# A change to a kernel

A Trainium2 kernel in Tile. Each change is traced through the code before it is run; then its result is given, and at the end why.

## The inputs

From the reference program:

~~~python
D_MODEL = 1024
BATCH = 1
SEQ = 1024
DEPTH = 2
N_MIXERS = 2
N_ATTN_LAYERS = (DEPTH + 1) // 2
N_HGRN_LAYERS = DEPTH // 2
ATTN_HEAD_DIM = 64
ATTN_HEADS = D_MODEL // ATTN_HEAD_DIM
DILATED_PATTERNS = ((128, 1), (512, 4), (2048, 16))
N_GROUPS = len(DILATED_PATTERNS)
ROPE_THETA = 10000.0
HGRN_EXPAND = 128
HGRN_HEADS = D_MODEL // HGRN_EXPAND
HGRN_DK = HGRN_EXPAND
HGRN_DV = D_MODEL // HGRN_HEADS
HGRN_CHUNK = 64
D_FF = 4 * D_MODEL
LN_EPS = 1e-5
RMS_EPS = 1e-6
DEEPNORM_ALPHA = (2 * DEPTH) ** 0.25
DEEPNORM_BETA = (8 * DEPTH) ** -0.25
kernel_name = 'hybrid_dilated_attn_hgrn2_deepnorm'
F32 = jnp.float32
_drawn_inputs = setup_inputs
def setup_inputs(seed: int = 0) -> dict:
    key = jax.random.key(seed)
    ks = jax.random.split(key, 13)
    d_attn_in = N_GROUPS * 3 * ATTN_HEADS * ATTN_HEAD_DIM
    d_attn_out = ATTN_HEADS * ATTN_HEAD_DIM
    d_hgrn_in = 2 * HGRN_HEADS * HGRN_DK + HGRN_HEADS * HGRN_DV
    d_hgrn_out = HGRN_HEADS * HGRN_DV
    nrm = lambda k, shape, scale: jax.random.normal(k, shape, F32) * scale
    return {
        'x': nrm(ks[0], (BATCH, SEQ, D_MODEL), 1.0),
        'attn_w_in': nrm(ks[1], (N_ATTN_LAYERS, D_MODEL, d_attn_in), D_MODEL ** -0.5),
        'attn_w_out': nrm(ks[2], (N_ATTN_LAYERS, d_attn_out, D_MODEL), d_attn_out ** -0.5 * DEEPNORM_BETA),
        'hgrn_w_in': nrm(ks[3], (N_HGRN_LAYERS, D_MODEL, d_hgrn_in), D_MODEL ** -0.5),
        'hgrn_w_out': nrm(ks[4], (N_HGRN_LAYERS, d_hgrn_out, D_MODEL), d_hgrn_out ** -0.5 * DEEPNORM_BETA),
        'hgrn_norm_g': 1.0 + nrm(ks[5], (N_HGRN_LAYERS, d_hgrn_out), 0.02),
        'lb_logits': nrm(ks[6], (DEPTH, HGRN_HEADS * HGRN_DK), 0.1),
        'ln_mix_g': 1.0 + nrm(ks[7], (DEPTH, D_MODEL), 0.02),
        'ln_mix_b': nrm(ks[8], (DEPTH, D_MODEL), 0.02),
        'ln_ffn_g': 1.0 + nrm(ks[9], (DEPTH, D_MODEL), 0.02),
        'ln_ffn_b': nrm(ks[10], (DEPTH, D_MODEL), 0.02),
        'ffn_w_up': nrm(ks[11], (DEPTH, D_MODEL, D_FF), D_MODEL ** -0.5),
        'ffn_w_down': nrm(ks[12], (DEPTH, D_FF, D_MODEL), D_FF ** -0.5 * DEEPNORM_BETA),
    }
def setup_inputs(seed=0):
    import zlib
    import numpy as np
    out = dict(_drawn_inputs(seed))
    spreads = {}
    factors = {'hgrn_norm_g': 60.239, 'lb_logits': 8.0}
    for name, (base, spread) in spreads.items():
        noise = np.random.default_rng([zlib.crc32(name.encode()), seed]).standard_normal(out[name].shape)
        drawn = base * np.exp(spread * noise) if base else spread * noise
        out[name] = __import__('jax').numpy.asarray(drawn.astype(out[name].dtype))
    for name, factor in factors.items():
        out[name] = (out[name] * factor).astype(out[name].dtype)
    return out
~~~

## The kernel

This version passes the check below. Parts that the changes do not touch are left out, as marked.

~~~python
import math
from contextlib import ExitStack
import concourse.bass as bass
import concourse.tile as tile
from concourse import mybir
from concourse.masks import make_identity
from concourse._compat import with_exitstack
F32 = mybir.dt.float32
F32R = mybir.dt.float32r
U8 = mybir.dt.uint8
AF = mybir.ActivationFunctionType
ALU = mybir.AluOpType
AX = mybir.AxisListType
P = 128
D = 1024
S = 1024
NK = D // P
HD = 64
NPAIR = 8
DIL = (1, 4, 16)
GORD = (2, 1, 0)
NG = 3
FF = 4096
NFF = FF // P
ALPHA = 4 ** 0.25
LN_EPS = 1e-5
RMS_EPS = 1e-6
CH = 64
NCH = S // CH
NSLOT = 50
NPRE = 2
PREA = 3
SPILL = (6, 5)
NKA = (6, 7)
EARLY = (2, 0)
NAHEAD = 8
NSTAY = 4
LATE = 2
LOADUP = 6
SPLITUP = 3
HOLD = 5
LOADDN = 8
SPLITDN = 2
SPLIT3 = 4
SHIFT = 4
LOADW = 8
SPLITW = 5
UNIT0 = 3
KEEP = {9: 2, 11: 3, 13: 4, 15: 5, 18: 6}
RESIDENT = 2
MIX = ((20, 21, 21, 24, 25, 30, 31, 32, 33, 33, 34, 35, 35, 36),
       (30, 31, 33, 34, 35, 37, 38, 39, 41, 41, 42, 42, 42, 43))
STATS = ((12, 13, 15), (21, 22, 24))
ROPES = ((-5, -3, -3, -1, 1, 2), (5, 7, 7, 9, 11, 11))
ROPES0 = ((-5, -2, -1, 2), (-4, 0, 1, 4))
OFFS = ((1, 3, 5, 7, 9, 11), (10, 12, 14, 16, 18, 20))
@with_exitstack
def trunk_kernel(
    ctx: ExitStack,
    tc: tile.TileContext,
    x: bass.AP,
    xT: bass.AP,
    w_attn: bass.AP,
    w_attn_out: bass.AP,
    w_hgrn: bass.AP,
    w_hgrn_out: bass.AP,
    hgrn_g: bass.AP,
    lb_logits: bass.AP,
    ln_mix_g: bass.AP,
    ln_mix_b: bass.AP,
    ln_ffn_g: bass.AP,
    ln_ffn_b: bass.AP,
    w_up: bass.AP,
    w_down: bass.AP,
    cos_t: bass.AP,
    sin_t: bass.AP,
    masks: bass.AP,
    cmask: bass.AP,
    smask: bass.AP,
    bsel: bass.AP,
    out: bass.AP,
):
    nc = tc.nc
    cp = ctx.enter_context(tc.tile_pool(name="cp", bufs=1))
    up = ctx.enter_context(tc.tile_pool(name="up", bufs=NSLOT))
    wp = ctx.enter_context(tc.tile_pool(name="wp", bufs=3))
    sp = ctx.enter_context(tc.tile_pool(name="sp", bufs=4))
    ps = ctx.enter_context(tc.tile_pool(name="ps", bufs=1, space=bass.MemoryType.PSUM))
    dp = ctx.enter_context(tc.tile_pool(name="dp", bufs=1, space=bass.MemoryType.DRAM))
    def U(name, dt=F32):
        return up.tile([P, 1024], dt, name=name, tag="u")
    def bank(tag, name):
        return ps.tile([P, 512], F32, name=name, tag=tag, bufs={"mm": 3, "s": 2, "pt": 2, "o": 1}[tag])
    def small(shape, name, bufs=4, dt=F32):
        return sp.tile(shape, dt, name=name, tag=name, bufs=bufs)
    act = nc.scalar.activation
    class in_order:
        def __init__(self, engines):
            self.engines = engines
        def __enter__(self):
            self.first = len(nc.cur_bb.bb.instructions)
        def __exit__(self, *_):
            before = {}
            for i in list(nc.cur_bb.bb.instructions)[self.first:]:
                if i.engine in self.engines:
                    if i.engine in before:
                        tc.add_manual_dep(i, before[i.engine], mybir.DependencyInfo(
                            mybir.DependencyClass.NoSync, mybir.DependencyReason.DATA), reason="in_order")
                    before[i.engine] = i.name
    nc.scalar.preload_act_table_set("natural_log_exp_and_others")
    ident = cp.tile([P, P], F32, name="ident")
    make_identity(nc, ident)
    eps_ln = cp.tile([P, 1], F32, name="eps_ln")
    nc.gpsimd.memset(eps_ln, LN_EPS)
    eps_rms = cp.tile([P, 1], F32, name="eps_rms")
    nc.gpsimd.memset(eps_rms, RMS_EPS)
    one = cp.tile([P, 1], F32, name="one")
    nc.gpsimd.memset(one, 1.0)
    def split(raw, hi, lo):
        act(hi, raw, AF.Copy)
        nc.vector.tensor_sub(lo, raw, hi.bitcast(F32))
    def w_load(ap, name):
        raw = U(name + "r")
        nc.sync.dma_start(raw, ap)
        hi = U(name + "h", F32R)
        lo = U(name + "l", F32R)
        split(raw, hi, lo)
        return hi, lo
    class XT:
        def __init__(self, name):
            self.hi = [U(name + "h", F32R) for _ in range(NK // 2)]
            self.lo = [U(name + "l", F32R) for _ in range(NK // 2)]
        def h(self, k, c=slice(0, 512)):
            return self.hi[k // 2][:, (k % 2) * 512 + c.start:(k % 2) * 512 + c.stop]
        def l(self, k, c=slice(0, 512)):
            return self.lo[k // 2][:, (k % 2) * 512 + c.start:(k % 2) * 512 + c.stop]
    def new_xT(half, name):
        return XT(name)
    def proj(w, xs):
        wh = w[0].rearrange("p (k c) -> p k c", c=P)
        wl = w[1].rearrange("p (k c) -> p k c", c=P)
        o = bank("mm", "pmm")
        for k in range(NK):
            nc.tensor.matmul(o, wh[:, k], xs.h(k), start=k == 0, stop=False)
            nc.tensor.matmul(o, wh[:, k], xs.l(k), start=False, stop=False)
            nc.tensor.matmul(o, wl[:, k], xs.h(k), start=False, stop=k == NK - 1)
        return o
    def rows(ps_t, a, w, t, dm, ks, start, stop):
        n = len(ks)
        for i, k in enumerate(ks):
            ah, al = a[k]
            wh, wl = w[k][:2]
            c = slice(dm * 512, dm * 512 + 512)
            nc.tensor.matmul(ps_t, ah(t), wh[:, c], start=start and i == 0, stop=False)
            nc.tensor.matmul(ps_t, ah(t), wl[:, c], start=False, stop=False)
            nc.tensor.matmul(ps_t, al(t), wh[:, c], start=False, stop=stop and i == n - 1)
    def bcast_rows(ap, name):
        t = U(name)
        nc.sync.dma_start(t, ap.rearrange("(o d) -> o d", o=1).broadcast_to([P, D]))
        return t
    def ln_math(z, gB, bB, store=None):
        st = small([P, 2, 6], "lnst")
        for i in range(2):
            nc.vector.bn_stats(st[:, i], z[:, i * 512:(i + 1) * 512])
        mv = small([P, 2], "lnmv")
        nc.vector.bn_aggr(mv, st)
        nc.vector.scalar_tensor_tensor(z, z, mv[:, 0:1], gB, op0=ALU.subtract, op1=ALU.mult)
        w = small([P, 4], "lnw")
        act(w[:, 0:1], mv[:, 1:2], AF.Ln, bias=eps_ln)
        act(w[:, 1:2], w[:, 0:1], AF.Exp, scale=-0.5)
        r = w[:, 1:2]
        nc.vector.tensor_scalar(w[:, 2:3], mv[:, 1:2], LN_EPS, r, op0=ALU.add, op1=ALU.mult)
        nc.vector.tensor_scalar(w[:, 2:3], w[:, 2:3], r, -0.5, op0=ALU.mult, op1=ALU.mult)
        nc.vector.tensor_scalar(w[:, 3:4], w[:, 2:3], 1.5, r, op0=ALU.add, op1=ALU.mult)
        if store is not None:
            for i in range(2):
                c = slice(i * 512, i * 512 + 512)
                nc.vector.scalar_tensor_tensor(z[:, c], z[:, c], w[:, 3:4], bB[:, c], op0=ALU.mult, op1=ALU.add)
                nc.sync.dma_start(store[:, c], z[:, c])
            return
        act(z, z, AF.Copy, scale=w[:, 3:4])
        nc.gpsimd.tensor_add(z, z, bB)
    def z_tr(z):
        out_ = []
        for j in range(2):
            pt = bank("pt", "lnpt")
            for i in range(4):
                k = j * 4 + i
                nc.tensor.transpose(pt[:, i * P:(i + 1) * P], z[:, k * P:(k + 1) * P], ident)
            out_.append(pt)
        return out_
    def put(his, los, src, c, eng=None):
        src = src.rearrange("p (k c) -> p k c", c=P)
        for i in range(2):
            hi = his[i].rearrange("p (k c) -> p k c", c=512)[:, :, c]
            lo = los[i].rearrange("p (k c) -> p k c", c=512)[:, :, c]
            act(hi, src[:, 2 * i:2 * i + 2], AF.Copy)
            (eng or nc.vector).tensor_sub(lo, src[:, 2 * i:2 * i + 2], hi.bitcast(F32))
    def ln_tr(t, z, xs):
        x_ = xs[t // 4]
        c = slice((t % 4) * P, (t % 4) * P + P)
        for j, pt in enumerate(z_tr(z)):
            put(x_.hi[2 * j:2 * j + 2], x_.lo[2 * j:2 * j + 2], pt, c)
    class Fast:
        def __init__(self, name):
            self.name, self.parts, self.raw, self.seen = name, {}, {}, []
        def tiles(self, n):
            if n not in self.parts:
                self.parts[n] = ([U(f"{self.name}{n}h", F32R) for _ in range(2)],
                                 [U(f"{self.name}{n}l", F32R) for _ in range(2)])
            return self.parts[n]
        def h(self, n, k):
            return self.parts[n][0][k // 2][:, (k % 2) * 512:(k % 2) * 512 + 512]
        def l(self, n, k):
            return self.parts[n][1][k // 2][:, (k % 2) * 512:(k % 2) * 512 + 512]
        def keep(self, n, t):
            if (n, t % 4 // 2) not in self.raw:
                self.raw[n, t % 4 // 2] = U(f"{self.name}{n}r")
            return self.raw[n, t % 4 // 2][:, (t % 2) * 512:(t % 2) * 512 + 512]
        def add(self, t, z):
            half, c = t // 4, slice((t % 4) * P, (t % 4) * P + P)
            first = not self.seen or self.seen[0] == half
            self.seen.append(half)
            v, g = nc.vector, nc.gpsimd
            p0, p1 = z_tr(z)
            def scratch(n):
                return wp.tile([P, 512], F32, name=f"fs{n}", tag="p" if n % 2 else "pts")
            def put_(n, src, eng=None):
                put(*self.tiles(n), src, c, eng)
            if half == 0:
                put_("11", p0)
                put_("21", p1)
            else:
                put_("22", p1)
            if first:
                a, b = ("11", "21") if half == 0 else ("12", "22")
                act(self.keep(a, t), p0, AF.Copy)
                act(self.keep(b, t), p1, AF.Copy)
                return
            t1, t2, t3, t4 = (scratch(n) for n in (1, 2, 3, 4))
            if half == 1:
                w12 = scratch(0)
                act(w12, p0, AF.Copy)
                v.tensor_sub(t3, p1, w12)
                g.tensor_sub(t1, w12, self.keep("11", t))
                put_("T3", t3)
                v.tensor_sub(t2, p1, t1)
                put_("T1", t1)
                g.tensor_sub(t4, self.keep("21", t), t2)
            else:
# ... lines 251 to 259 left out
    def parts_of(src, name):
        t = U(name, F32R)
        split(src, t[:, 0:512], t[:, 512:1024])
        return t
    def attention(pre, hc):
# ... lines 265 to 268 left out
        def block(u, t):
            pr, g = u
            return (g * 3 + t) * NPAIR + pr
        pairs = [[(block(u, 1), block(u, 0)) for u in us] + [(block(us[0], 2), block(us[1], 2))] for us in groups]
        ORDA = (2, 1, 6, 7, 4, 5, 3)
        seq = [(gi, i, j) for gi in range(len(groups)) for i in ORDA for j in range(3)]
        L, R = slice(0, 512), slice(512, 1024)
        xtd = dp.tile([7, 2, P, 2048], F32, name="xtd")
        opT, xr, xc = {}, {}, {}
        def load_x(b, q, cs=(slice(0, 1024),)):
            half, k0 = int(b[1]) - 1, (int(b[0]) - 1) * 2048 + q * 1024
            xr.setdefault(b, []).append(U("x" + b))
            for c in cs:
                nc.sync.dma_start(xr[b][q][:, c], xT[half, :, k0 + c.start:k0 + c.stop])
        def combine_x(name, x, y, eng):
            xc[name] = [U("x" + name) for _ in range(2)]
            for q in range(2):
                eng.tensor_sub(xc[name][q], x[q], y[q])
        def combine_T(i):
            v = nc.vector
            if i == 6:
                combine_x("T1", xr["12"], xr["11"], v)
                combine_x("T2", xr["22"], xc["T1"], v)
            elif i == 7:
                combine_x("T3", xr["22"], xr["12"], v)
            elif i == 4:
                combine_x("T4", xr["21"], xc["T2"], v)
# ... lines 296 to 311 left out
        def keep_T(m):
            for n, part in enumerate(opT[m]):
                for q in range(2):
                    nc.sync.dma_start(xtd[ORDA[m] - 1, n][:, q * 1024:(q + 1) * 1024], part[q].bitcast(F32))
        def get_T(m, n):
            if m >= 7 * len(groups):
                return
            i = ORDA[m % 7]
            if m >= 7 and m % 7 < RESIDENT:
                opT[m] = opT[m % 7]
                return
            if m < 7:
                if m not in opT:
                    opT[m] = make_T(i)
                return
            if m not in opT:
                opT[m] = [None, None]
            opT[m][n] = [U("xhl"[0] + "hl"[n], F32R) for _ in range(2)]
            for q in range(2):
                nc.sync.dma_start(opT[m][n][q].bitcast(F32), xtd[i - 1, n][:, q * 1024:(q + 1) * 1024])
        raw, H = {}, {}
        def load_w(n):
            if n >= len(seq):
                return
            gi, i, j = seq[n]
            for half in {1: (0,), 2: (0,), 6: (0, 1), 7: (0, 1), 3: (0, 1), 5: (1,), 4: (1,)}[i]:
                if (gi, j, half) not in raw:
                    raw[gi, j, half] = U("w" + "ab"[half])
                    nc.sync.dma_start(raw[gi, j, half], w_attn[pairs[gi][j][half]])
        def first_w(j, c):
            if (0, j, 0) not in raw:
                raw[0, j, 0] = U("wa")
            nc.sync.dma_start(raw[0, j, 0][:, c], w_attn[pairs[0][j][0]][:, c])
        comb = {}
        def split_w_(n):
            if n >= len(seq):
                return
            gi, i, j = seq[n]
            v = nc.vector
            a = [raw[gi, j, half][:, c] if (gi, j, half) in raw else None for half in (0, 1) for c in (L, R)]
            if i == 6:
                t = U("wc")
                s1, s2 = comb[gi, j] = t[:, L], t[:, R]
                v.tensor_add(s1, a[2], a[3])
                v.tensor_sub(s2, s1, a[0])
            elif i == 7:
                v.tensor_sub(a[2], a[0], a[2])
            elif i == 4:
                s2 = comb[gi, j][1]
                v.tensor_sub(s2, raw[gi, j, 0][:, R], s2)
            src = a[{2: 1, 1: 0, 7: 2, 4: 3}[i]] if i in (2, 1, 7, 4) else comb[gi, j][0 if i == 5 else 1]
            t = H[n] = U("H", F32R)
            act(t[:, L], src, AF.Copy)
            lows[n] = src
        lows = {}
        def low_w(n):
            if n in lows:
                v = nc.vector
                v.tensor_sub(H[n][:, R], lows.pop(n), H[n][:, L].bitcast(F32))
        mask = cp.tile([P, 384], F32, name="mask")
        sel = cp.tile([P, NG * P], F32R, name="bsel")
        frow = U("frow", F32R)
        mdram = dp.tile([NPAIR, NG, 2, 2, S], F32, name="mdram")
        def constants():
            nc.sync.dma_start(cosT, cos_t)
            nc.sync.dma_start(sinT, sin_t)
            nc.sync.dma_start(mask, masks)
        def constants2():
            selw = wp.tile([P, 512], F32, name="selw", tag="p")[:, :NG * P]
            nc.sync.dma_start(selw, bsel)
            act(sel, selw, AF.Copy)
            nc.gpsimd.memset(frow.bitcast(F32), 0.0)
        def cls(tl, g):
            d = DIL[g]
            return tl if d == 1 else tl.rearrange("p (r n) -> p n r", r=d)
        def nat(ap, g):
            d = DIL[g]
            return ap if d == 1 else ap.rearrange("p (n r) -> p n r", r=d)
        def rope(e, g, nm):
            rot = U("rot")
            for b4 in range(4):
                o = (b4 ^ 1) * 32
                nc.sync.dma_start(rot[b4 * 32:b4 * 32 + 32, :], e[o:o + 32, :])
            qT = U(nm)
            nc.vector.tensor_mul(cls(qT, g), nat(e, g), nat(cosT, g))
            return qT, (lambda: nc.vector.tensor_mul(rot, rot, sinT),
                        lambda: nc.vector.tensor_add(cls(qT, g), cls(qT, g), nat(rot, g)))
        def pieces(pr, g, qT, kT, vT, og, sS):
            st = {}
            def has_prev(b):
                return (g == 0 and b > 0) or (g == 1 and b % 2 == 1)
            def vtrans():
                vn = U("vn")
                for j in range(2):
                    pt = bank("pt", "vpt")
                    for i in range(4):
                        b = j * 4 + i
                        nc.tensor.transpose(pt[:, i * P:(i + 1) * P], vT[:, b * P:(b + 1) * P], ident)
                    act(vn[:, j * 512:(j + 1) * 512], pt, AF.Copy)
                st["vn"] = vn
            def qk(b0):
# ... lines 413 to 422 left out
                for j in range(2):
# ... lines 424 to 427 left out
                    p = wp.tile([P, 2, 256], F32, name="p", tag="p")
# ... lines 429 to 436 left out
            def ptr(b):
                p = st.pop(("p", b))
                nb = 2 if has_prev(b) else 1
                pt = bank("pt", "ppt")
                for h in range(2):
                    for i in range(nb):
                        nc.tensor.transpose(pt[:, (h * nb + i) * P:(h * nb + i + 1) * P],
                                            p[:, h, i * P:(i + 1) * P], ident)
                pts = wp.tile([P, 512], F32, name="pts", tag="pts")
                act(pts[:, :2 * nb * P], pt[:, :2 * nb * P], AF.Copy)
                st["pt", b] = pts
# ... lines 448 to 460 left out
                if b % 4 == 3:
                    hb = b // 4
                    d = DIL[g]
                    if d == 1:
                        act(og[:, hb * 512:(hb + 1) * 512], o, AF.Copy)
                    else:
                        r = d // 2
                        act(og.rearrange("p (n r) -> p r n", r=d)[:, hb * r:(hb + 1) * r, :],
                            o.rearrange("p (r n) -> p r n", r=r), AF.Copy)
            return [
                [lambda: qk(0), vtrans],
                [lambda: qk(2), lambda: ptr(0), lambda: ptr(1)],
                [lambda: pv(0), lambda: pv(1), lambda: qk(4), lambda: ptr(2), lambda: ptr(3)],
                [lambda: pv(2), lambda: pv(3), lambda: qk(6), lambda: ptr(4), lambda: ptr(5)],
                [lambda: pv(4), lambda: pv(5), lambda: ptr(6), lambda: ptr(7)],
                [lambda: pv(6), lambda: pv(7)],
            ]
        def combine_tr(pr, g, sS, ml):
            pt = bank("pt", "mpt")
            nc.tensor.transpose(pt[:32, 0:P], sS.rearrange("p w a b -> p (w a b)"), ident)
            sr = small([32, P], "sr", 2)
            act(sr, pt[:32, 0:P], AF.Copy)
            yield
            md = mdram[pr, g]
            nc.sync.dma_start(md.rearrange("w h (b q) -> (w h b) q", q=P), sr)
            yield
            d = DIL[g]
            for w in range(2):
                if d == 1:
                    nc.sync.dma_start(ml[:, w, 0, :], md[w].rearrange("h (i n) -> (h i) n", n=P))
                else:
                    for h in range(2):
                        nc.sync.dma_start(
                            ml[8 * h:8 * h + 8, w, g, :].rearrange("i (r n) -> i r n", r=d),
                            md[w, h].rearrange("(r i n) -> i r n", r=d, i=8))
            yield
        def combine(pr, ml):
            def cv(tl, g):
                d = DIL[g]
                return tl if d == 1 else tl.rearrange("p (r n) -> p n r", r=d)
            m = ml[:, 0]
            l = ml[:, 1]
            v = nc.vector
            mn = small([16, P], "mn", 1)
            v.tensor_tensor(nat(mn, 1), nat(m[:, 0], 1), cv(m[:, 1], 1), op=ALU.min)
            v.tensor_tensor(nat(mn, 2), nat(mn, 2), cv(m[:, 2], 2), op=ALU.min)
            for g in range(NG):
                v.tensor_sub(cv(m[:, g], g), nat(mn, g), cv(m[:, g], g))
            act(m, m, AF.Exp)
            yield
            v.tensor_mul(l, l, m)
            den = mn
            v.tensor_add(nat(den, 1), nat(l[:, 0], 1), cv(l[:, 1], 1))
            v.tensor_add(nat(den, 2), nat(den, 2), cv(l[:, 2], 2))
            yield
            v.reciprocal(den, den)
            for g in range(NG):
                v.tensor_mul(nat(l[:, g], g), cv(m[:, g], g), nat(den, g))
            fh = wp.tile([P, 512], F32R, name="fh", tag="p")[:16, :NG * P].rearrange("p (g t) -> p g t", t=P)
            fl = wp.tile([P, 512], F32R, name="fl", tag="pts")[:16, :NG * P].rearrange("p (g t) -> p g t", t=P)
            act(fh, l, AF.Copy)
            yield
            v.tensor_sub(fl, l, fh.bitcast(F32))
            yield
            for g in range(NG):
                for i, f in enumerate((fh, fl)):
                    r = 4 * g + 2 * i
                    nc.sync.dma_start(frow[r:r + 2, :].bitcast(F32).rearrange("h (i t) -> h i t", t=P),
                                      f[:, g, :].bitcast(F32))
            yield
        def combine_mul(pr, og, hb):
            c = slice(hb * 512, hb * 512 + 512)
            acc = og[0]
            for g in GORD:
                fb = bank("pt", "fb")
                nc.tensor.matmul(fb, sel[:, g * P:(g + 1) * P], frow[:, c], start=True, stop=True)
                nc.vector.tensor_mul(og[g][:, c], og[g][:, c], fb)
                yield
            nc.vector.tensor_add(og[2][:, c], og[2][:, c], og[1][:, c])
            nc.vector.tensor_add(acc[:, c], acc[:, c], og[2][:, c])
            yield
            if hb:
                if pr < SPILL[0]:
                    nc.sync.dma_start(ond[0, pr], acc)
                    oN.append(ond[0, pr])
                else:
                    oN.append(acc)
            yield
        oN = []
        fill = {}
        def at(slot, f):
            fill.setdefault(slot, []).append(f)
        ep, acc, part = {}, {}, {}
        ml, ogs = {}, {}
        def half_of(tile, h, d):
            if d == 1:
                return tile[:, h * 512:h * 512 + 512]
            n = 512 // d
            return tile.rearrange("p (r n) -> p n r", r=d)[:, h * n:(h + 1) * n, :]
        def product(n):
            gi, i, j = seq[n]
            begin, end = i in (2, 1, 5), i in (2, 4, 3)
            if begin:
                acc[j] = bank("mm", "pmm")
            o, w = acc[j], H.pop(n)
            hi, lo = opT[n // 3]
            for k in range(4):
                wh, wl = w[:, k * P:(k + 1) * P], w[:, 512 + k * P:512 + (k + 1) * P]
                c = slice(k % 2 * 512, k % 2 * 512 + 512)
                nc.tensor.matmul(o, wh, hi[k // 2][:, c], start=begin and k == 0, stop=False, skip_group_check=True)
                nc.tensor.matmul(o, wh, lo[k // 2][:, c], start=False, stop=False, skip_group_check=True)
                nc.tensor.matmul(o, wl, hi[k // 2][:, c], start=False, stop=end and k == 3, skip_group_check=True)
            v = nc.vector
            if i == 2:
                ep[gi, j, 0] = U("vT" if j == 2 else "e")
                if j == 2:
                    part[0] = U("vp")
            if i == 6:
                ep[gi, j, 1] = U("vT" if j == 2 else "e")
            dx, dy = (DIL[u[1]] for u in groups[gi]) if j == 2 else (1, 1)
            ex, ey = ep[gi, j, 0], ep.get((gi, j, 1))
            c11, c12 = half_of(ex, 0, dx), half_of(ex, 1, dx)
            ox, oy = (o if d == 1 else o.rearrange("p (n r) -> p n r", r=d) for d in (dx, dy))
            if j == 2:
                p2 = u3 = part[0][:, L]
                u2 = part[0][:, R]
                p2, u2 = (t if dx == 1 else t.rearrange("p (n r) -> p n r", r=dx) for t in (p2, u2))
                u3 = u3 if dy == 1 else u3.rearrange("p (n r) -> p n r", r=dy)
            else:
                p2, u2 = c11, c12
                u3 = half_of(ey, 1, dy) if ey is not None else None
            if i == 2:
                act(p2, ox, AF.Copy)
            elif i == 1:
                v.tensor_add(c11, ox, p2)
            elif i == 6:
                act(u2, ox, AF.Copy)
            elif i == 7:
                act(u3, oy, AF.Copy)
            elif i == 4:
                act(half_of(ey, 0, dy), oy, AF.Copy)
            elif i == 5:
                v.tensor_add(half_of(ey, 1, dy), oy, u3)
            else:
                v.tensor_add(c12, ox, u2)
        res = {}
        tail = []
        def unit_work(gi, a, base):
            pr, g = groups[gi][a]
            if pr not in ml:
                ml[pr] = small([16, 2, NG, P], "ml", 1)
                ogs[pr] = [None] * NG
            sS = small([P, 2, 2, 8], "stats", 3)
            adds = {}
            def rope_of(t):
                res[a, t], adds[t] = rope(ep.pop((gi, a, 0 if t == 1 else 1)), g, "qT" if t == 0 else "kT")
            def begin():
                ogs[pr][g] = U("og")
                p = pieces(pr, g, res.pop((a, 0)), res.pop((a, 1)), ep.pop((gi, 2, a)), ogs[pr][g], sS)
                for f in p[0]:
                    f()
                work.extend(p[1:])
            work = []
            later = [lambda: [f() for f in work.pop(0)] for _ in range(5)]
            trs = combine_tr(pr, g, sS, ml[pr])
            stats = [lambda: next(trs, None)] * 3
            mix = []
            if g == GORD[-1]:
                steps = combine(pr, ml[pr])
                mix = [lambda: next(steps, None)] * 5
                for hb in range(2):
                    muls = combine_mul(pr, ogs[pr], hb)
                    mix += [lambda muls=muls: next(muls, None)] * (4 + hb)
            return adds, rope_of, [begin] + later, stats, mix
        order = in_order((mybir.EngineType.PE, mybir.EngineType.DVE))
        order.__enter__()
        load_x("21", 0, (L, R))
        first_w(0, R)
        load_x("21", 1, (L, R))
        for c in (R, L):
            for j in range(3):
                if (c, j) != (R, 0):
                    first_w(j, c)
            if c == R:
                for q in range(2):
                    load_x("11", q)
        for b in ("12", "22"):
            for q in range(2):
                load_x(b, q)
        for n in range(LOADW):
            load_w(n)
        opT[0] = make_T(2, lambda: (split_w_(0), low_w(0)))
        for n in range(1, 6):
            split_w_(n)
            low_w(n)
        for n in range(len(seq)):
            gi, i, j = seq[n]
            load_w(n + LOADW)
            if j == 0 and n // 3 < 6:
                get_T(n // 3 + 1, 1)
            if n == 3:
                split_w_(6)
                split_w_(7)
            if j == 1 and n // 3 >= 5:
                get_T(n // 3 + 2, 0)
            if j == 2 and n // 3 >= 5:
                get_T(n // 3 + 2, 1)
            if n == 11:
                constants()
            if n == 30:
                constants2()
            if n == 36:
                hc.append(hgrn_consts())
            if n == len(seq) - 2 * PREA - 3:
                early = pre(oN)
            if n >= len(seq) - 2 * PREA - 1:
                next(early, None)
            if n == 0:
                combine_T(6)
            if n in KEEP:
                keep_T(KEEP[n])
            product(n)
            for f in fill.pop(n, []):
                f()
            low_w(n + SPLITW - 2)
            if n > 2:
                split_w_(n + SPLITW)
            if n % 21 == 14:
                last = gi == len(groups) - 1
                base = n + 7
                work = [unit_work(gi, a, base) for a in range(2)]
                for a in range(2):
                    adds, rope_of, core, stats, mix = work[a]
                    steps = [f for t in range(2) for f in (lambda rope_of=rope_of, t=t: rope_of(t),
                                                           lambda adds=adds, t=t: adds[t][0](),
                                                           lambda adds=adds, t=t: adds[t][1]())]
                    if last:
                        both = [lambda f=f: (f[0](), f[1]()) for f in (steps[1:3], steps[4:6])]
                        tail.append(([steps[0], both[0], steps[3], both[1]], core, stats, mix))
                        continue
                    for k, f in zip(ROPES[a], steps):
                        at(base + k, f)
                    for k, f in enumerate(core):
                        at(base + UNIT0 + OFFS[a][k], f)
                    for k, f in zip(STATS[a], stats):
                        at(base + k, f)
                    for k, f in zip(MIX[a], mix):
                        at(base + k, f)
                if last:
                    for a in range(2):
                        for k, f in list(zip(ROPES0[a], tail[a][0])):
                            if k < -1:
                                at(base + k, f)
                                tail[a][0].remove(f)
        order.__exit__()
        (ra, ca, sa, _), (rb, cb, sb_, mx) = tail
        done = [f for n in sorted(fill) for f in fill[n]]
        mine = [[ra[0]], [rb[0], rb[1]], [ra[1]], [ca[0], rb[2]], [ca[1]], [cb[0]], [ca[2]], [cb[1]], [ca[3]], [cb[2]],
                [ca[4]] + sa, [cb[3]], [ca[5]], [cb[4]] + sb_, [cb[5]], mx[:1], mx[1:3], mx[3:5], [],
                mx[5:7], mx[7:10], mx[10:]]
        lists = [done[k:k + 1] + (mine[k] if k < len(mine) else []) for k in range(max(len(done), len(mine)))]
        return oN, lists
    class Out:
        def __init__(self, w_dram, name, mixer):
            self.w_dram, self.name, self.mixer = w_dram, name, mixer
            self.w, self.raw, self.xo = {}, {}, [None, None]
        def load_w(self, k):
            raw = U("wor")
            self.w[k] = (U("woh", F32R), U("wol", F32R), raw)
            self.split_w(k, 0)
        def pre_steps(self, oN):
            for k in range(PREA):
                self.load(k, oN, 0)
                raw = U("wor")
                self.w[k] = (None, None, raw)
                nc.sync.dma_start(raw[:, :512], self.w_dram[k][:, :512])
            def steps():
                for k in range(PREA):
                    raw = self.w[k][2]
                    hi, lo = U("woh", F32R), U("wol", F32R)
                    self.w[k] = hi, lo, raw
                    split(raw[:, :512], hi[:, :512], lo[:, :512])
                    yield
                    self.split_k(k, 0)
                    yield
            return steps()
        def split_w(self, k, dm):
            hi, lo, raw = self.w[k]
            c = slice(dm * 512, dm * 512 + 512)
            nc.sync.dma_start(raw[:, c], self.w_dram[k][:, c])
            split(raw[:, c], hi[:, c], lo[:, c])
            if dm == 1:
                self.w[k] = (hi, lo)
        def load(self, k, oN, h):
            if k >= SPILL[self.mixer]:
                self.raw[k] = oN[k]
                return
            self.raw[k] = U("onr")
            c = slice(h * 512, h * 512 + 512)
            nc.sync.dma_start(self.raw[k][:, c], oN[k][:, c])
        def split_k(self, k, h):
            if self.xo[h] is None:
                self.xo[h] = new_xT(h, self.name + "o")
            split(self.raw[k][:, h * 512:(h + 1) * 512], self.xo[h].h(k), self.xo[h].l(k))
        def pre(self, oN):
            for k in range(NPRE):
                self.load(k, oN, 0)
                self.load_w(k)
            for k in range(NPRE):
                self.split_k(k, 0)
    def outproj_ln(pr, oN, fill, resid, gB_ap, bB_ap, keep):
        a = {}
        w = pr.w
        xo = pr.xo
        name = pr.name
        split_k = pr.split_k
        for k in range(NK):
            a[k] = (lambda t, k=k: xo[t // 4].h(k, slice((t % 4) * P, (t % 4) * P + P)),
                    lambda t, k=k: xo[t // 4].l(k, slice((t % 4) * P, (t % 4) * P + P)))
        nka = NKA[pr.mixer]
        for k in range((PREA, NPRE)[pr.mixer], nka):
            pr.load(k, oN, 0)
            pr.load_w(k)
            split_k(k, 0)
        for k in range(nka):
            pr.split_w(k, 1)
        z = []
        def load_z(t):
            while len(z) <= min(t, 7):
                zt = U("z")
                nc.sync.dma_start(zt, resid(len(z)))
                z.append(zt)
        load_z(2)
        parts = {}
        total = max(len(fill), 1)
        count = [0, 0]
        ticks = 3 * nka + 5 * 7
        def tick():
            count[0] += 1
            while fill and count[1] * ticks < count[0] * total:
                for f in fill.pop(0):
                    f()
                count[1] += 1
        def stage_a(tiles, ks):
            os = [bank("mm", "pmm") for _ in tiles]
            for k in ks:
                for (t, dm), o in zip(tiles, os):
                    rows(o, a, w, t, dm, (k,), k == ks[0], k == ks[-1])
                    tick()
            for (t, dm), o in zip(tiles, os):
                c = slice(dm * 512, dm * 512 + 512)
                nc.vector.scalar_tensor_tensor(z[t][:, c], z[t][:, c], ALPHA, o, op0=ALU.mult, op1=ALU.add)
                parts[t, dm] = ks
        ahead = [k for k in range(NK)]
        def second(n):
            for _ in range(n):
                if ahead and len(oN) > ahead[0]:
                    k = ahead.pop(0)
                    pr.load(k, oN, 1)
                    split_k(k, 1)
        ks = list(range(nka))
        stage_a([(0, 0), (1, 0), (2, 0)], ks)
        for n, (t, dm) in enumerate([(0, 1), (1, 1), (2, 1), (3, 0), (3, 1)]):
            load_z(max(t, 1) + 1)
            if n in (1, 3) and len(w) < NK:
                k = len(w)
                pr.load_w(k)
                pr.split_w(k, 1)
            k = len(ks)
            if k < 7 and len(oN) > k and k < len(w):
                pr.raw[k] = oN[k]
                split_k(k, 0)
                ks = ks + [k]
            stage_a([(t, dm)], ks)
            if n >= EARLY[pr.mixer]:
                second(2)
        while len(w) < NK:
            k = len(w)
            pr.load_w(k)
            pr.split_w(k, 1)
        while fill:
            for f in fill.pop(0):
                f()
        for k in range(len(ks), NK):
            pr.raw[k] = oN[k]
            split_k(k, 0)
        gB = bcast_rows(gB_ap, "gB")
        bB = bcast_rows(bB_ap, "bB")
        second(NK)
        xn = Fast(name + "f")
        def tr(t):
            xn.add(t, z[t])
        def fin(t, dms=(0, 1)):
            load_z(t)
            for dm in dms:
                o = bank("mm", "pmm")
                c = slice(dm * 512, dm * 512 + 512)
                old = parts.get((t, dm), [])
                rows(o, a, w, t, dm, [k for k in range(NK) if k not in old], True, True)
                if old:
                    nc.vector.tensor_add(z[t][:, c], o, z[t][:, c])
                else:
                    nc.vector.scalar_tensor_tensor(z[t][:, c], z[t][:, c], ALPHA, o, op0=ALU.mult, op1=ALU.add)
            if 1 in dms:
                ln_math(z[t], gB, bB)
                nc.sync.dma_start(keep[t * P:(t + 1) * P, :], z[t])
        fin(0)
        fin(4, (0,))
        fin(1)
        fin(4, (1,))
        fin(2)
        fin(5, (0,))
        fin(3)
        tr(0)
        fin(5, (1,))
        tr(1)
        tr(2)
        fin(6, (0,))
        tr(3)
        fin(6, (1,))
        fin(7)
        late = []
        for t in (4, 5, 6, 7):
            late += [None] * LATE + [lambda t=t: tr(t)]
        return xn, late
    def ffn(li, xf, late, res, gB_ap, bB_ap, last, pre=None):
        hd = hds[li]
        SRC = ("A11", "A12", "S4", "A22", "S1", "S2", "S3")
        NB = ("11", "21", "22", "T4", "T1", "T2", "T3")
        NP = NFF // 2
        v, g = nc.vector, nc.gpsimd
        L, R = slice(0, 512), slice(512, 1024)
# ... lines 893 to 897 left out
        def key(p, half, i):
            return p, half, p < NAHEAD and i < 3
# ... lines 900 to 912 left out
        def split_up(n):
# ... lines 914 to 923 left out
            if i in (6, 7):
                c1 = wp.tile([P, 512], F32, name="wc1", tag="p")
                c2 = wp.tile([P, 512], F32, name="wc2", tag="pts")
# ... lines 927 to 935 left out
        def high_up(p, i, src):
            t = H[p, i] = U("H", F32R)
            act(t[:, L], src, AF.Copy)
            lows.append((t, src))
        lows = []
        def low_up():
            while lows:
                t, src = lows.pop(0)
                v.tensor_sub(t[:, R], src, t[:, L].bitcast(F32))
        def pair_tile(p, name):
            if name not in st[p]:
                st[p][name] = U("up" + name)
            return st[p][name][:, L], st[p][name][:, R]
        def acc(p, i):
            n = "A" if i < 3 else "B" if i in (6, 7) else "D" if i == 4 else "C"
            if n not in st[p]:
                even = ("mm", "mm", "mm")
                odd = ("s", "s", "o")
                tags = odd if p % 2 else even
                st[p][n] = bank("mm" if p < NAHEAD and n == "A" else tags["ABCD".index(n) % 3], "pup")
            return st[p][n]
        def store(p, n, ap):
            nc.sync.dma_start(hd[SRC.index(n), p], ap)
        def square(p, n, c):
            act(c, c, AF.Relu)
            act(c, c, AF.Square)
            if n:
                store(p, n, c)
# ... lines 964 to 1007 left out
        def sum_up(n):
            for f, o_, a_, b_, p, name in [sums.pop(0) for _ in range(min(n, len(sums)))]:
                f(o_, a_, b_)
                store(p, name, o_)
        ORD = (1, 6, 7, 5, 4, 2)
        PASS = ((0, 1), (2,), (3,))
# ... lines 1014 to 1016 left out
        def held(n, j):
            if (n, j // 2) not in hold:
                hold[n, j // 2] = U("hold")
            return hold[n, j // 2][:, (j % 2) * 512:(j % 2) * 512 + 512]
# ... lines 1021 to 1052 left out
        def split_down(n):
            if n >= len(steps):
                return
            if n in ops:
                return
            first = len(nc.cur_bb.bb.instructions)
            split_step(n)
            if n - HOLD in begun:
                for i in list(nc.cur_bb.bb.instructions)[first:]:
                    tc.add_manual_dep(i, begun[n - HOLD], mybir.DependencyInfo(
                        mybir.DependencyClass.NoSync, mybir.DependencyReason.DATA), reason="hold")
        def split_step(n):
            i, j, qs = steps[n]
            t, r = rows_.pop(n)
            if i == 3:
                S_ = wp.tile([P, 512], F32R, name="d3s", tag="pts")
# ... lines 1069 to 1076 left out
            S_ = parts_of(t, "dS")
# ... lines 1078 to 1112 left out
        def piece(n, q):
            if (n, q // 2) not in sb:
                sb[n, q // 2] = U("sb" + n)
            return sb[n, q // 2][:, (q % 2) * 512:(q % 2) * 512 + 512]
        def residual(q0):
            for t in range(q0, q0 + 4):
                z[t] = U("z")
                nc.sync.dma_start(z[t], res[t * P:(t + 1) * P, :])
        def mix(t, c, other):
            v.scalar_tensor_tensor(z[t][:, c], z[t][:, c], ALPHA, other, op0=ALU.mult, op1=ALU.add)
        def plus(t, c, o):
            v.tensor_add(z[t][:, c], o, z[t][:, c])
        xn = [None, None]
        def tr(t):
            if xn[t // 4] is None:
                xn[t // 4] = new_xT(t // 4, f"f{li}n")
            ln_tr(t, z[t], xn)
        def norm_of(t):
            if last:
                ln_math(z[t], norm["g"], norm["b"], out[t * P:(t + 1) * P, :])
                return
            ln_math(z[t], norm["g"], norm["b"])
            nc.sync.dma_start(x3d[t * P:(t + 1) * P, :], z[t])
        def finish(t):
            norm_of(t)
            if not last:
                tr(t)
        def after(n):
            i, j, qs = steps[n]
            x_, y_ = cur.get("x"), cur.get("y")
            if j == 8 and i == 7:
                residual(4)
# ... lines 1145 to 1239 left out
    def hgrn_consts():
        lg = cp.tile([P, 2, 8], F32, name="lg")
        nc.sync.dma_start(lg, lb_logits)
        cc = {}
        def c8(name):
            cc[name] = cp.tile([P, 8], F32, name="hc_" + name)
            return cc[name]
# ... lines 1247 to 1249 left out
        e = cp.tile([P, 2, 8], F32, name="hc_e")
# ... lines 1251 to 1263 left out
        def safe_ln(src, name):
            t = c8(name)
            v.tensor_scalar(t, src, 1e-18, None, op0=ALU.max)
            act(t, t, AF.Ln)
            return t
        def cut(t, src, name):
            m = c8(name)
            v.tensor_scalar(m, src, 0.0, None, op0=ALU.is_gt)
            v.tensor_mul(t, t, m)
            v.tensor_scalar(m, m, -1.0, 1e30, op0=ALU.add, op1=ALU.mult)
            v.tensor_add(t, t, m)
        A = safe_ln(lb, "A")
        cut(A, lb, "Am")
        C = safe_ln(oml, "C")
# ... lines 1278 to 1288 left out
        CA = c8("CA")
        v.tensor_sub(CA, C, A)
        g = cp.tile([P, 8], F32, name="hg")
        nc.sync.dma_start(g, hgrn_g)
        cm = cp.tile([P, 512], U8, name="cm")
        cmf = wp.tile([P, 512], F32, name="cmf", tag="p")
# ... lines 1295 to 1298 left out
        def __init__(self):
            self.order = [(hd, t) for hd in range(8) for t in (1, 0, 2)]
            self.loaded = {}
        def prefetch(self, i):
            if i < len(self.order) and i not in self.loaded:
                hd, t = self.order[i]
                self.loaded[i] = w_load(w_hgrn[t * 8 + hd], "w")
    def hgrn(xs, late, consts, pre, gw):
# ... lines 1307 to 1313 left out
        def head_pieces(hd, kd, kd2, qd, vT, dec, oNt):
            st = {}
            def trans(src, name):
                d = U(name)
                for j in range(2):
                    pt = bank("pt", "hpt")
                    for i in range(4):
                        b = j * 4 + i
                        nc.tensor.transpose(pt[:, i * P:(i + 1) * P], src[:, b * P:(b + 1) * P], ident)
                    act(d[:, j * 512:(j + 1) * 512], pt, AF.Copy)
                st[name] = d
            def amat(j):
                s = bank("s", "as")
                for i in range(4):
                    t = j * 4 + i
                    nc.tensor.matmul(s[:, i * P:(i + 1) * P], kd[:, t * P:(t + 1) * P], qd[:, t * P:(t + 1) * P],
                                     start=True, stop=True, skip_group_check=True)
                nc.vector.copy_predicated(aTs[j], cm, s)
# ... lines 1332 to 1349 left out
            def state(c):
                return st["S"][c // 8][:, (c % 8) * P:(c % 8 + 1) * P]
            def omat(j):
# ... lines 1353 to 1363 left out
                sq = wp.tile([P, 512], F32, name="sq", tag="p")
# ... lines 1365 to 1374 left out
                on = wp.tile([P, 512], F32, name="on", tag="pts")
# ... lines 1376 to 1378 left out
            def otr(j):
                on = st.pop(("on", j))
                pt = bank("pt", "opt")
                for i in range(4):
                    nc.tensor.transpose(pt[:, i * P:(i + 1) * P], on[:, i * P:(i + 1) * P], ident)
                act(oNt[:, j * 512:(j + 1) * 512], pt, AF.Identity, scale=gT[:, hd:hd + 1])
                if hd < SPILL[1] and j == 1:
                    nc.sync.dma_start(ond[1, hd], oNt)
# ... lines 1387 to 1467 left out
    ond = dp.tile([2, NK, P, S], F32, name="ond")
    hds = [dp.tile([7, NFF // 2, P, 512], F32, name=f"hd{i}") for i in range(2)]
    p1d = dp.tile([2, NAHEAD, P, 512], F32, name="p1d")
    x1d = dp.tile([S, D], F32, name="x1d")
    x3d = dp.tile([S, D], F32, name="x3d")
    x5d = dp.tile([S, D], F32, name="x5d")
# ... lines 1474 to 1486 left out
def _constants():
# ... lines 1488 to 1503 left out
    cmask = np.tile(cm, (1, 4))
# ... lines 1505 to 1513 left out
    def cols(w):
        n = w.shape[-1] // P
        return w.reshape(NK, P, n, P).transpose(2, 1, 0, 3).reshape(n, P, NK * P)
# ... lines 1517 to 1536 left out
def kernel(**inputs):
# ... lines 1538 to 1544 left out
    args = [nc.dram_tensor(k, v.shape, _mybir.dt.from_np(v.dtype), kind="ExternalInput").ap()
            for k, v in arrays.items()]
    o = nc.dram_tensor("out_0_dram", (S, D), F32, kind="ExternalOutput").ap()
# ... lines 1548 to 1552 left out
~~~

## The check

Each version is built for the chip and then run in the instruction-level simulator with its race detector on. The run must end, and the outputs must be finite and agree with the reference within bounds. A version can fail by a data race, a semaphore race, a deadlock, NaN or inf, wrong values, a read of memory that it has not written, or a refusal by the build. The simulator fills memory that was never written with NaN and refuses most reads of bytes that still belong to an earlier tile. Tile gives a tile its slot at its first write; tiles of one tag take their slots in the order in which the code first writes them, while other ready work may be reordered; a deadlock over slots is found when the kernel is built. The race detector takes semaphore waits and drains, with what follows from them, as order. Queue order serves between TensorE's matmuls and transposes, except in the row-tile case below; on another engine it does not order a compute instruction's write after an earlier compute instruction's read, whatever the distance. It also counts as data races, when nothing orders them, two engines on one PSUM bank and 32-partition quadrant, reads included; two matmuls from different row tiles of one tiling mode into one bank and quadrant; and two Pool instructions in which different Q7 cores both read or both write the same 16 partitions, the cores being counted from each operand's start partition. A wait on an engine's compute instruction covers its earlier compute instructions. Most reads of SBUF or PSUM bytes last written under another tensor's name are refused, padding included.

## Change 1, to the kernel above

~~~diff
--- before.py
+++ after.py
@@ -658,9 +658,6 @@
             load_w(n + LOADW)
             if j == 0 and n // 3 < 6:
                 get_T(n // 3 + 1, 1)
-            if n == 3:
-                split_w_(6)
-                split_w_(7)
             if j == 1 and n // 3 >= 5:
                 get_T(n // 3 + 2, 0)
             if j == 2 and n // 3 >= 5:
@@ -683,8 +680,8 @@
             for f in fill.pop(n, []):
                 f()
             low_w(n + SPLITW - 2)
-            if n > 2:
-                split_w_(n + SPLITW)
+            for m in {0: (), 1: (), 2: (), 3: (6, 7, 8)}.get(n, (n + SPLITW,)):
+                split_w_(m)
             if n % 21 == 14:
                 last = gi == len(groups) - 1
                 base = n + 7
~~~

### Trace

1. The diff, in order.
- Hunk 1 removes the `n == 3` block that ran `split_w_(6)` and `split_w_(7)` ahead of `product(3)`. It touches the "u"-tag tiles `wc` and `H`, the dict `lows`, and the ScalarE and VectorE instructions behind them.
- Hunk 2 replaces `if n > 2: split_w_(n + SPLITW)` by a loop over `{0: (), 1: (), 2: (), 3: (6, 7, 8)}.get(n, (n + SPLITW,))`, placed after `low_w(n + SPLITW - 2)`. No DMA, PSUM tag or shape is edited.

2. Which indices are split? Before the loop, `opT[0] = make_T(2, lambda: (split_w_(0), low_w(0)))` is handed index 0, and `for n in range(1, 6)` covers 1 to 5. In the loop, n = 0, 1, 2 give nothing, n = 3 gives 6, 7, 8, n = 4 gives 9, and n = 10 gives 15. At the end `split_w_` returns on `if n >= len(seq)`. Every index is split once, as in the old code, so the set of high halves is complete.

3. Is the raw data there for the later splits? `load_w` ran for 0 to 7 before the loop, and n = 0 loads 8. Indices 6, 7, 8 have i = 6 and j = 0, 1, 2, so `raw[0, j, 1]` exists for each. `comb[gi, j]` is made in that same i = 6 branch, before its first use. This closes on `load_w(n + LOADW)` with LOADW = 8.

4. Do the new positions upset slots or order? `wc` and `H` for 6 and 7 are now first written after `product(3)`. That product has i = 1, j = 0 and makes no "u" tile, because only i = 2 and i = 6 call `U`. It pops H[3], and it does not need H[6]. No wait cycle follows from the printed lines. The body of `make_T` is left out, and nothing here depends on it beyond the calls shown.

5. Where is the low half of each H written? `split_w_` only does `act(t[:, L], src, AF.Copy)` and records `lows[n] = src`. Columns 512 to 1023 are written by `low_w` alone, under the guard `if n in lows`. Calls to it before the loop cover 0 to 5. Inside the loop the call is `low_w(n + 3)`: n = 0, 1, 2 ask for 3, 4, 5, already popped, so they do nothing.

6. What happens at n = 3? The order is now `product(3)`, then `low_w(6)`, then `split_w_(6)`, `split_w_(7)`, `split_w_(8)`. When `low_w(6)` runs, 6 is not yet a key of `lows`, so the guard skips it silently. In the old code the removed block had set `lows[6]` earlier in the same trip.

7. Does a later call recover it? n = 4 calls `low_w(7)`, and 7 is in `lows` by then. n = 5 calls `low_w(8)`, n = 6 calls `low_w(9)`, and the argument only rises. A middle trip, n = 10, calls `low_w(13)`, which was split at n = 8. So only index 6 is missed, and `lows[6]` stays unpopped to the end.

8. Who reads those bytes? At n = 6, `product(6)` takes `H.pop(6)` and slices `wl = w[:, 512 + k * P:512 + (k + 1) * P]` for k = 0 to 3, which is the whole right half. The line `nc.tensor.matmul(o, wl, hi[k // 2][:, c], ...)` loads it as the stationary operand. Nothing has written these 2 KiB per partition under the name H[6].

9. What do the bytes hold? If the slot is one released by an earlier tile, such as H[0], the simulator refuses the read as another tile's bytes. If it is fresh among the 50 slots, it holds the NaN fill of memory never written. Either case is a read of unwritten memory, met before any result reaches an output. The slot choice is not settled by printed lines.

10. Weighing: indices 7 and up, raw loads and slots hold. The missed `low_w(6)` is certain on every schedule, since it is decided while the code is traced. The forecast is a failure at the `wl` matmuls of `product(6)`, by reading an unwritten half tile; NaN spreading from a fresh slot is the lesser alternative label.

Verdict before the run: it reads memory that it has not written, or goes out of bounds (chance of passing: 2 in 100).

### Result

The version read memory that it had not written, or went out of bounds.

~~~text
RuntimeError: Attempt to read data for sbuf tensor H_248 (id: 56) accessed memory that's uninitialized
~~~

## Trying a fix

Steps 5 to 8 found this fault. `H_248` is one of the tiles named "H"; the message does not give its index, but by those steps only `H[6]` loses its right half. The repair must run `low_w(6)` after `split_w_(6)` and before `product(6)`, with the splits left where the change puts them.

~~~diff
--- before.py
+++ after.py
@@ -683,4 +683,6 @@
             for m in {0: (), 1: (), 2: (), 3: (6, 7, 8)}.get(n, (n + SPLITW,)):
                 split_w_(m)
+            if n == 3:
+                low_w(6)
             if n % 21 == 14:
                 last = gi == len(groups) - 1
~~~

After the three splits, `lows` holds 6, so `low_w(6)` writes columns 512 to 1023 from the second half of `wc`, which is intact until i = 4. Indices 7 and 8 still get theirs at n = 4 and n = 5. No tile is added, and the order of first writes in tag "u" stays that of the failing version. The remaining risk is a slot deadlock from the later splits, but the VectorE work before them depends only on products up to 3, so it looks small. Chance of passing: 92 in 100.

The patched version passed the check.

The run confirms that the read is no longer refused and that order, slots and values hold; the patched version was not run on a chip. The patch cures the fault and keeps all three splits after `product(3)`. Moving `low_w(n + SPLITW - 2)` below the split loop would also serve by the code, untested. The forecast's remark on "the VectorE work before them" rests partly on left-out lines of `make_T`.

## Why change 1 failed

The deciding rule comes from the check: a version can fail by a read of memory that it has not written, and the simulator refused this one, by a plain matmul. Before the change, the `if n == 3:` block put `split_w_(6)` ahead of `product(3)`, and so ahead of the only call that asks for index 6. A chip would be harmed too (not run): by the code, TensorE would multiply whatever bytes lay there into the product as the low weights.

The trace in hindsight. The forecast was right, and by the right cause. Steps 5 to 8 decided it, and they hold. The result settles which of step 10's two labels applies: the message says "uninitialized", so the read itself was refused and no NaN spread was reported. Which slot the tile took, left open in step 9, is not printed. Step 4 touched the left-out body of `make_T`; the patched version, which keeps the splits in their new place, passed, so no slot deadlock arises there.

To carry over. When a producer is moved past a consumer that skips silently on a missing key, as `low_w` does, replay the first trips and check that each index is still produced before the only call that asks for it.
